# A change to a kernel

A Trainium2 kernel in raw Bass. Each change is traced through the code before it is run; then its result is given, and at the end why.

## The inputs

From the reference program:

~~~python
D_MODEL = 2048
BATCH = 1
SEQ = 256
DEPTH = 2
GRID_W = 64
CTX_LEN = 256
ROPE_THETA = 10000.0
Q_BLOCK = 128
LN_EPS = 1e-6
RMS_EPS = 1e-6
A_HEADS = 8
A_Q_LORA = 768
A_KV_LORA = 512
A_NOPE = 128
A_ROPE = 64
A_V = 128
A_SCALE = (A_NOPE + A_ROPE) ** -0.5
B_HEADS = 8
B_KV_HEADS = 2
B_GROUP = B_HEADS // B_KV_HEADS
B_HEAD_DIM = 128
B_SCALE = B_HEAD_DIM ** -0.5
A_WIDTH = A_HEADS * A_V
B_WIDTH = B_HEADS * B_HEAD_DIM
ATTN_WIDTH = A_WIDTH + B_WIDTH
ATTN_IN = A_Q_LORA + A_KV_LORA + A_ROPE + B_WIDTH + 2 * B_KV_HEADS * B_HEAD_DIM + ATTN_WIDTH
C_EXPAND = 2
C_WIDTH = C_EXPAND * D_MODEL
C_GROUPS = 16
C_GROUP_DIM = C_WIDTH // C_GROUPS
N_EVEN = (DEPTH + 1) // 2
N_ODD = DEPTH // 2
DEEPNORM_ALPHA = (2.0 * DEPTH) ** 0.25
DEEPNORM_BETA = (8.0 * DEPTH) ** -0.25
DEPTH_2 = 1
MIX_WIDTH = D_MODEL
HEAD_DIM = 128
DELTA_WIDTH = MIX_WIDTH // 2
N_DELTA_HEADS = DELTA_WIDTH // HEAD_DIM
DILATED_WIDTH = MIX_WIDTH - DELTA_WIDTH
N_BRANCH = 3
ATTN_BLOCK = 128
def setup_inputs(seed=0):
    out = dict(first_inputs(seed))
    for name, value in second_inputs(seed + 1).items():
        if name != "x":
            out[name + "_2"] = value
    return out
def setup_inputs(seed=0):
    import zlib
    import numpy as np
    out = dict(_drawn_inputs(seed))
    spreads = {}
    factors = {'ctx': 8.0,
     'c_ctx': 4.612,
     'ada_b': 8.0,
     'w_in_attn': 2.682,
     'wq_b': 8.0,
     'q_lora_norm': 8.0,
     'kv_lora_norm': 8.0,
     'wkv_b': 3.773,
     'q_norm_b': 8.0,
     'k_norm_b': 8.0,
     'norm_mix_w_2': 3.936,
     'delta_norm_w_2': 6.729,
     'norm_ffn_w_2': 11.956,
     'norm_final_w_2': 7.927}
    for name, (base, spread) in spreads.items():
        noise = np.random.default_rng([zlib.crc32(name.encode()), seed]).standard_normal(out[name].shape)
        drawn = base * np.exp(spread * noise) if base else spread * noise
        out[name] = __import__('jax').numpy.asarray(drawn.astype(out[name].dtype))
    for name, factor in factors.items():
        out[name] = (out[name] * factor).astype(out[name].dtype)
    return out
~~~

## The kernel

This version passes the check below. Parts that the changes do not touch are left out, as marked.

~~~python
from contextlib import ExitStack
import itertools
import math
import numpy as np
import concourse.bass as bass
from concourse import mybir
F32 = mybir.dt.float32
F32R = mybir.dt.float32r
I32 = mybir.dt.int32
ALU = mybir.AluOpType
ACT = mybir.ActivationFunctionType
AX = mybir.AxisListType
D = 2048
KT = 16
T = 256
UNIT = 2048
SLOTS = 4
HIGH = 3
A_SCALE = (128 + 64) ** -0.5
B_SCALE = 128 ** -0.5
SLAB = 53100
KEEP = 9360
ALPHA = 4.0 ** 0.25
# ... lines 24 to 41 left out
    cols, at, n = {}, [], 0
# ... lines 43 to 49 left out
    return cols, np.ascontiguousarray(np.concatenate(at, axis=1))
def constants():
# ... lines 52 to 67 left out
    base = [("ident", eye), ("ones", np.ones((128, 128))), ("mean", np.full((128, 128), 1.0 / D)),
# ... lines 69 to 80 left out
    up = (p[:, None] <= p[None, :]).astype(np.float32)
# ... lines 82 to 101 left out
class Linear:
    def __init__(self, name, w, kts, segs, outs, split, rows=0):
# ... lines 104 to 108 left out
        self.groups, used = [], 512
        for i, (m, cols) in enumerate(outs):
            if used + cols > 512:
                self.groups.append([])
                used = 0
            self.groups[-1].append((i, m, used, cols))
            used += cols
        self.us = []
def plan():
# ... lines 118 to 147 left out
        for x, base in (("q", 4128), ("k", 4128 + 3072), ("v", 4128 + 6144)):
# ... lines 149 to 171 left out
    for name, n in order:
        L = lin[name]
# ... lines 174 to 178 left out
LIN, UNITS, HEAD = plan()
# ... lines 180 to 185 left out
    for u, (L, k0, k1) in enumerate(UNITS):
# ... lines 187 to 192 left out
def pack_later(inputs):
    w = np.asarray(inputs["ada_w"])
    out = np.empty((len(LATER), 4, 128, 2048), np.float32)
    for n, (layer, blk) in enumerate(LATER):
# ... lines 197 to 199 left out
def pack_columns(inputs):
    return np.ascontiguousarray(np.concatenate(
        [np.asarray(inputs[src], np.float32).reshape(n, 128).T for _, src, n in COLUMNS], axis=1))
def plan_later():
    steps, ends = {}, {}
    first, n = LIN["ckv"].us[0], 0
    wq, oA, fg = LIN[("wq", 0)].us[0], LIN[("oA", 0)].us[0], LIN[("fg", 0, 0)].us[0]
    credit = 0.0
    for u in range(first, len(UNITS)):
# ... lines 209 to 211 left out
        last = LIN[("oA", 3)].us[3]
        while n < 64 and (credit >= 1 or (u == last and n < 48)):
            credit = max(0.0, credit - 1)
            steps.setdefault(u, []).append(n)
            if n % 4 == 3:
                ends.setdefault(min(u + 2, last) if n < 48 else u + 2, []).append(n // 4)
# ... lines 218 to 229 stand in the diff
    def restart(self):
        self.held = {}
    def up(self, sem, *names, by=1):
        self.held[sem] = self.held.get(sem, 0) + by
        for n in names:
            self.value[n] = (sem, self.held[sem])
        return self.handle(sem), by
    def now(self, sem):
        return self.handle(sem), self.held.get(sem, 0)
class Banks:
# ... lines 240 to 244 left out
    def claim(self, ring, name):
        i = self.turn.get(ring, 0)
        self.turn[ring] = i + 1
        b = ring[i % len(ring)]
        before = self.holds.get(b)
        self.holds[b] = name
        self.where[name] = b
        return b, before
# ... lines 253 to 255 left out
class Blank:
    def then_inc(self, sem, n):
        return self
    def wait_ge(self, sem, n):
        return self
    def dma_start(self, *a, **k):
        return self
# ... lines 263 to 266 left out
    def copy(self, *a, **k):
        return self
    def mul(self, *a, **k):
        return self
    def activation(self, *a, **k):
        return self
    def tensor_copy(self, *a, **k):
        return self
    def tensor_tensor(self, *a, **k):
        return self
# ... lines 277 to 292 left out
def program(nc, a, out, cmaps):
    with ExitStack() as ctx:
        made = {}
        def sem(name):
            if name not in made:
                made[name] = ctx.enter_context(nc.semaphore(name))
            return made[name]
        base = -(-nc.sbuf_base // 32) * 32
        ctx.enter_context(nc.sbuf_tensor("slab", [128, SLAB], F32))
        pieces = {}
        def piece(o, n, dt):
            if (o, n, dt) not in pieces:
                name = f"{'r' if dt == F32R else 'f'}_{o}_{n}"
                pieces[(o, n, dt)] = nc.alloc_sbuf_tensor_at(name, [128, n], dt, offset=base + 4 * o)
            return pieces[(o, n, dt)]
# ... lines 308 to 310 left out
        up, now = tally.up, tally.now
        def at(*name):
            if counting[0]:
                return None, 0
            s, v = tally.value[name]
            return sem(s), v
        def ps(*name):
            return psum[banks.where[name]]
        def claim(e, ring, *name):
            b, before = banks.claim(ring, name)
            if before is not None:
                e.wait_ge(*at("out", *before))
# ... lines 323 to 338 left out
            def take(self, *dims):
                return self.place(*dims)[0]
# ... lines 341 to 346 left out
        W = Region(0, UNIT * (SLOTS + HIGH))
        raw = [W.place(UNIT) for _ in range(SLOTS)]
        high = [W.place(UNIT) for _ in range(HIGH)]
        K = Region(W.size, KEEP)
        R = Region(W.size + KEEP, SLAB - KEEP - W.size)
        C = K.const("base")
# ... lines 353 to 358 left out
        def V(name, i=0, n=1):
            return col[:, first_col[name] + i:first_col[name] + i + n]
        cv, cvr = K.take(16, 2), K.place(16, 4)[1]
# ... lines 362 to 364 left out
        end, K.at = K.at, acc_at
        Sst = K.take(8, 128)
        assert K.at <= end
        X = K.take(KT, T)
# ... lines 369 to 371 left out
        cs = K.take(2, T)[0:32, :, :]
        dm = K.take(3, 16)
        ab, alg, dtb = K.take(2, 32), K.take(16), K.take(16)
        gg, bt, tg = K.take(2, 16), K.take(2, 16), K.take(2, 16)
        cum, etot, ecum = K.take(2, 2, 8), K.take(2, 2, 8), K.take(2, 2, 8)
# ... lines 377 to 388 stand in the diff
        qn, qp = qnp[:, 0:8, :], qnp[:, 8:16, :]
        HChi = gate_r
        HCT, HLT = (HChi, HCr), (HLhi, HLr)
        flat_c, flat_l = (v.rearrange("p a b -> p (a b)") for v in (HC, HL))
        kn_ = [v[:, 0:2048].rearrange("p (a b) -> p a b", a=4) for v in (flat_l, flat_c)]
# ... lines 394 to 399 stand in the diff
                    [t2[:, 1024 * i:1024 * i + 1024].rearrange("p (a b) -> p a b", a=4) for i in range(2)])
        probs = [at_place(flat_c[:, 2048:3584], flat_c[:, 0:2048]), at_place(high[0][0][:, 0:1536], high[1][0])]
        R.at = 0
        (Hf, Hlo), Hhi = R.place(KT, T), R.place(KT, T)[1]
        H = (Hhi, Hlo)
# ... lines 405 to 413 left out
        assert R.at <= R.size - UNIT
        R.at = after_H
# ... lines 416 to 425 left out
        R.at = sb_at
        Sb = R.take(3, 768)
        dq, dk, dv = ([R.take(*d) for _ in range(2)] for d in ((6, T), (6, T), (3, 2, 256)))
        mark1, R.at = R.at, mix_at
        Pt, rt = [R.take(6, T)], [R.take(512)]
        assert R.at <= mix_at + 8 * T
        R.at = mark1
# ... lines 433 to 437 left out
        R.at = mark0
# ... lines 439 to 442 left out
        R.at = 0
        gX, gY, gXT, gAT = R.take(4, 512), R.take(4, 512), R.take(4, 512), R.take(4, 512)
        assert R.at == after_H
        R.at = mark1
# ... lines 447 to 449 left out
        R.at = after_H
# ... lines 451 to 457 left out
        v4 = lambda v: v.rearrange("p (a b) -> p a b", a=4)
# ... lines 459 to 461 left out
        def unit_view(buf, u):
            L, k0, k1 = UNITS[u]
            return buf[:, 0:(k1 - k0) * L.width]
        def unit_cut(buf, u):
            L, k0, k1 = UNITS[u]
            return unit_view(buf, u).rearrange("p (k c) -> p k c", k=k1 - k0)
        def first_unit(name):
            return LIN[name].us[0]
        att = [(h, qt) for h in list(range(8, 16)) + list(range(8)) for qt in range(2)]
# ... lines 471 to 480 stand in the diff
                    *up("out_dma", ("out stored",), by=16))
            e.wait_ge(*at("out stored"))
        def mm(e, o, lhsT, rhs, start, stop):
            return e.matmul(o, lhsT, rhs, start=start, stop=stop, skip_group_check=True)
        def pe_unit(e, name, n, held, operands, ready=None):
            L = LIN[name]
            u, k0, k1 = L.us[n], L.cuts[n], L.cuts[n + 1]
            e.wait_ge(*at("lo", u) if L.split else at("landed", u))
            for kt in range(k0, k1):
                for step in (ready(kt) if ready is not None else []):
                    e.wait_ge(*at(*step))
                for q, members in enumerate(L.groups):
                    if kt == 0:
                        held[q] = claim(e, LINS, "lin", name, q)
                    for x, (i, m, off, cols) in enumerate(members):
# ... lines 496 to 508 stand in the diff
                        names.append(("used", u))
                    if names:
                        ins.then_inc(*up("pe_linear", *names))
            for blk in LATER_ENDS.get(u, []):
                pe_later_end(e, blk)
        def pe_linear(e, name, operands, ready=None, side=None, rate=1):
            held = {}
            for n in range(LIN[name].n):
# ... lines 517 to 520 left out
            e.wait_ge(*at("later summed", 4 * n + 3))
            for i in range(4):
                ins = mm(e, o[:, i:i + 1], acc[n % 2][:, i * 128:(i + 1) * 128], ones[:, 0:1], i == 0, True)
            ins.then_inc(*up("pe_ada", ("ps", "later", n)))
        def turn_four(e, o, src, sem_name, *names):
            for j in range(4):
# ... lines 527 to 544 stand in the diff
            for kt in range(4):
                c4r = cvr[:, 4 * n + kt, :]
                mm(e, held[blk][0:4, :], c4r, hi[:, kt, :], n + kt == 0, False)
                ins = mm(e, held[blk][0:2, :], c4r[:, 0:2], lo[:, kt, :], False, n + kt == 6)
            ins.then_inc(*up("pe_linear", ("used", u), *([("ps", "ada", blk)] if n == 3 else [])))
        def pe_ada_turn(e, blk):
            o = claim(e, SIDE, "adaT", blk)
            e.wait_ge(*at("const base"))
            e.wait_ge(*at("out", "ada", blk))
            for i in range(4):
                ins = mm(e, o[:, 2 * i:2 * i + 2], mrow[0:4, i * 128:(i + 1) * 128], C["twice"][0:4, :], i == 0, True)
            ins.then_inc(*up("pe_ada", ("ps", "adaT", blk)))
        def pe_head(e):
            held = {"cq": {}, "qb0": {}, "ckv": {}}
            e.wait_ge(*at("cv split"))
            for s, (name, n) in enumerate(HEAD):
                if name[0] == "ada":
                    pe_ada_unit(e, name[1], n, held)
                elif name == "ckv":
# ... lines 564 to 573 stand in the diff
            o = claim(e, SIDE, "rms", name)
            for i in range(tiles):
                if i % 2 == 0:
                    yield
                e.wait_ge(*at("rms sq", name, i))
                mm(e, o[:, 0:n], ones, tmpA[i % 2][:, 0:n], i == 0, i == tiles - 1).then_inc(
                    *up("pe_norm", ("rms mm", name, i), ("ps", "rms", name)))
        def pe_norms_first(e):
            yield from pe_rms_cols(e, "cq", 6, T)
            yield
            yield
            yield from pe_rms_cols(e, "ckv", 4, 512)
# ... lines 586 to 595 left out
        def pe_apply(e, name, slot, p, hs):
            e.wait_ge(*at("hrs", name))
            o = claim(e, SIDE, "apply", name, p)
            for x, h in enumerate(hs):
# ... lines 600 to 604 left out
        def pe_qk(e):
# ... lines 606 to 609 left out
            for p in range(5):
                if p < 4:
                    pe_apply(e, "qb", 0, p, (2 * p, 2 * p + 1))
                if p > 0:
                    e.wait_ge(*at("applied", "qb", p - 1))
# ... lines 615 to 629 left out
        def pe_attention(e):
            for i in range(NATT + 4):
                if i < NATT:
                    h, qt = att[i]
                    qq = slice(qt * 128, (qt + 1) * 128)
                    if h >= 8:
                        e.wait_ge(*at("roped", ("qb", (h - 8) // 2)))
# ... lines 637 to 766 left out
        def pe_delta(e):
# ... lines 768 to 788 left out
            for dr in range(2):
# ... lines 790 to 817 left out
                for l in range(1, 7):
                    for n in range(4):
                        o = claim(e, ALLB, "Y", dr, l, n)
                        e.wait_ge(*at("L", dr, l, n))
                        e.wait_ge(*at("X", dr, l - 1, n))
# ... lines 823 to 881 left out
        def tensor_program(e):
# ... lines 883 to 962 left out
            for tt in range(2):
                for q in range(4):
                    o = claim(e, SIDE, "fT", tt, q)
                    e.wait_ge(*at("h4", 4 * q + 3))
                    turn_four(e, o, lambda j: Hf[:, 4 * q + j, tt * 128:(tt + 1) * 128], "pe_norm", ("ps", "fT", tt, q))
        ahead_act, ahead_dve = [0], [0]
        def act_hi(e, upto):
# ... lines 970 to 978 stand in the diff
            for n in range(L.n):
                if L.split:
                    act_hi(e, L.us[n] + 2)
                run_on(side, rate[n] if isinstance(rate, list) else rate)
        def act_out(e, name, q, dst, src, *names):
            e.wait_ge(*at("ps", "lin", name, q))
            return e.copy(dst, src(ps("lin", name, q))).then_inc(*up("act_out", ("out", "lin", name, q), *names))
        whole = lambda b: b[:, :]
        pair = lambda b: two(b[:, :])
        def act_const(e, name, view):
            e.dma_start(view["all"], a["const_" + name]).then_inc(*up("const_" + name, ("const " + name,), by=16))
        def act_head(e):
            e.dma_start(col, a["columns"]).then_inc(*up("columns", ("columns",), by=16))
# ... lines 992 to 1038 stand in the diff
            e.activation(rs[:, tt, :], mv[:, tt, 1:2], ACT.Sqrt, bias=eps).then_inc(*up("act_head", ("deviation", tt)))
        def act_normalise(e, tt):
            e.wait_ge(*at("scale", tt))
# ... lines 1042 to 1052 stand in the diff
            e.wait_ge(*at("out", "xh", 3, 3))
            for x in range(4 * q, 4 * q + 4):
                v = HL[:, x, :]
                e.activation(v, v, ACT.Identity, bias=mod[0][:, x, 0:1], scale=mod[0][:, 16 + x, 0:1]).then_inc(*up("act_h"))
            e.wait_ge(*now("act_h"))
            e.copy(HLhi[:, 4 * q:4 * q + 4, :], HL[:, 4 * q:4 * q + 4, :]).then_inc(*up("act_h", ("h hi", q)))
        def act_hc(e, q):
            e.wait_ge(*at("ctx modulated", q))
            e.copy(HChi[:, 4 * q:4 * q + 4, :], HC[:, 4 * q:4 * q + 4, :]).then_inc(*up("act_h", ("hc hi", q)))
        def act_squares(e, kind, name, tiles, tmps, n):
            for i, v in enumerate(tiles):
                if i >= 2:
                    e.wait_ge(*at(kind + " mm", name, i - 2))
                e.activation(tmps[i % 2][:, 0:n], v, ACT.Square).then_inc(*up("act_norm", (kind + " sq", name, i)))
                if i % 2 == 1:
                    yield
        def act_rms_cols(e, name, tiles, n, count):
            yield from act_squares(e, "rms", name, tiles, tmpA, n)
            e.wait_ge(*at("ps", "rms", name))
            if name == "ckv":
                e.wait_ge(*at("rms", "cq", 5))
# ... lines 1074 to 1077 left out
        def act_norms_first(e):
            e.wait_ge(*at("out", "lin", "cq", 2))
            yield from act_rms_cols(e, "cq", [cq[:, i, :] for i in range(6)], T, 768)
            e.wait_ge(*at("out", "lin", "ckv", 3))
# ... lines 1082 to 1087 left out
        def act_qk(e):
# ... lines 1089 to 1093 left out
            e.wait_ge(*at("roped", ("qb", 3)))
# ... lines 1095 to 1098 left out
        def act_attention(e):
            for i in range(NATT + 4):
                if i < NATT:
                    scale = A_SCALE if att[i][0] < 8 else B_SCALE
                    if i == 0:
                        e.wait_ge(*at("used", LIN["kb"].us[1]))
                    if i == 16:
                        e.wait_ge(*at("used", LIN[("gate", 1)].us[3]))
# ... lines 1107 to 1112 left out
                if 0 <= j < NATT:
# ... lines 1114 to 1117 left out
                    e.copy(probs[j // 16][1][(j // 2) % 2][:, :, qt * 128:(qt + 1) * 128], v4(ps("tp", j)[:, :])).then_inc(
                        *up("act_att", ("out", "tp", j)))
                yield
        def act_square_sum(e, name, src, source, tmps, sq, free):
            for q in range(8):
# ... lines 1123 to 1126 left out
                e.activation(two(tmps[q % 2][:, :]), src[:, 2 * q:2 * q + 2, :], ACT.Square).then_inc(*up("act_norm", (name, "sq", q)))
# ... lines 1128 to 1131 left out
        def act_affine(e, name, layer, into):
            for i in range(0, KT, 2):
                e.wait_ge(*at(name, "done", i // 2))
                v = X[:, i, :]
                e.activation(v, v, ACT.Identity, bias=V("ln_b", 16 * layer + i), scale=V("ln_g", 16 * layer + i)).then_inc(
                    *up("act_norm", (into, "in", i)))
        def act_fourier(e, blk):
            half = blk // 4
            for gi in range(2):
# ... lines 1141 to 1143 left out
                e.copy(ac[gi], two(ps("tok", blk, gi)[:, :])).then_inc(*up("act_dft", ("out", "tok", blk, gi)))
            yield
            for gi in range(3):
                if gi < 2:
# ... lines 1148 to 1151 left out
                    e.copy(qs[gi], pq[:, :, 129:T]).then_inc(*up("act_dft", ("q kept", blk, gi)))
                    e.copy(ys[gi][:, :, 0:129:128], pq[:, :, 0:129:128]).then_inc(*up("act_dft", ("ends kept", blk, gi)))
                if gi > 0:
                    i = 4 * (blk % 4) + 2 * (gi - 1)
                    e.wait_ge(*at("fy", blk, gi - 1))
                    e.copy(fyhi[:, i:i + 2, :], fy[:, i:i + 2, :]).then_inc(*up("act_dft", ("fy hi", blk, gi - 1)))
# ... lines 1158 to 1166 left out
        def act_dilated(e, hf):
            for i in range(8):
# ... lines 1169 to 1175 left out
                if 0 <= j < 4:
# ... lines 1177 to 1181 left out
                    e.copy(dst[:, 0:4, qt * 128:(qt + 1) * 128], v4(ps("dt1", hf, j)[:, :])).then_inc(*up("act_dil", ("out", "dt1", hf, j)))
                    e.wait_ge(*at("ps", "dt2", hf, j))
                    e.copy(dst[:, 4:6, qt * 128:(qt + 1) * 128], two(ps("dt2", hf, j)[:, 0:T])).then_inc(
                        *up("act_dil", ("out", "dt2", hf, j)))
                j = i - 4
                if 0 <= j < 4 and j % 2 == 1:
                    hh = j // 2
                    e.wait_ge(*at("ps", "dtv", hf, hh))
                    e.copy(mixed[:, 8 + 2 * hf + hh, :], ps("dtv", hf, hh)[:, 0:T]).then_inc(
                        *up("act_dil", ("out", "dtv", hf, hh), ("mixed", 8 + 2 * hf + hh)))
                yield
        def act_gates(e):
            e.wait_ge(*at("gates landed"))
            e.wait_ge(*at("raw g"))
# ... lines 1196 to 1203 left out
        def act_conv(e):
            for t in range(25):
                if t > 0:
                    e.wait_ge(*at("conv", t - 1))
                    e.activation(qkv[:, t - 1, :], qkv[:, t - 1, :], ACT.Silu).then_inc(*up("act_conv", ("qkv", t - 1)))
                yield
        def act_delta(e):
            for name, slot, g0 in (("dlq", 0, 0), ("dlk", 1, 8)):
                e.wait_ge(*at("qkv", g0 + 7))
# ... lines 1213 to 1218 left out
            for c in range(2):
                for q in range(2):
                    e.wait_ge(*at("ps", "vT", c, q))
                    e.copy(qkv[:, 16 + 4 * q:20 + 4 * q, c * 128:(c + 1) * 128], v4(ps("vT", c, q)[:, :])).then_inc(
# ... lines 1223 to 1262 left out
        def act_ffn(e, b):
# ... lines 1264 to 1267 left out
            e.activation(o0, o0, ACT.Silu).then_inc(*up("act_ffn", ("fsilu", b)))
# ... lines 1269 to 1271 left out
            if half == 1 and b == 11:
                e.wait_ge(*at("used", LIN[("oX", 0, 3)].us[5]))
            e.copy(acthi[:, i:i + 2, :], act[:, i:i + 2, :]).then_inc(*up("act_ffn", ("act hi", b)))
            yield
        def scalar_program(e):
# ... lines 1277 to 1294 left out
            def gate_out(b):
                for q in range(2):
                    i = 4 * b + 2 * q
                    e.wait_ge(*at("ps", "lin", ("gate", b), q))
                    e.activation(gate[:, i:i + 2, :], pair(ps("lin", ("gate", b), q)), ACT.Silu).then_inc(
# ... lines 1300 to 1320 left out
            for q in range(8):
                e.wait_ge(*at("y", 2 * q + 1))
                e.copy(HCr[:, 2 * q:2 * q + 2, :], gate[:, 2 * q:2 * q + 2, :]).then_inc(*up("act_att", ("y hi", q)))
# ... lines 1324 to 1332 left out
            for i in range(KT):
                e.wait_ge(*at("h1 f", i))
                e.copy(Hhi[:, i, :], Hf[:, i, :]).then_inc(*up("act_norm", ("h1 hi", i)))
            side = None
            for half in range(2):
                for b in range(4):
# ... lines 1339 to 1341 left out
                    for q in range(2):
                        i = 4 * b + 2 * q
                        if half == 1 and b + q == 0:
                            e.wait_ge(*at("used", LIN[("oF", 0, 3)].us[3]))
                        e.wait_ge(*at("ps", "lin", ("fg", half, b), q))
                        e.activation(fy[:, i:i + 2, :], pair(ps("lin", ("fg", half, b), q)), ACT.Silu).then_inc(
# ... lines 1348 to 1362 left out
            e.dma_start(pos_i, a["positions_2"][0, :].partition_broadcast(32)).then_inc(*up("positions", ("positions",), by=16))
# ... lines 1364 to 1366 left out
            for i in range(KT):
                e.wait_ge(*at("h2 f", i))
                e.copy(Hhi[:, i, :], Hf[:, i, :]).then_inc(*up("act_norm", ("h2 hi", i)))
# ... lines 1370 to 1400 left out
            for b in range(2):
                act_units(e, ("z", b), conv)
                for q in range(2):
                    i = 4 * b + 2 * q
                    e.wait_ge(*at("ps", "lin", ("z", b), q))
                    e.activation(z[:, i:i + 2, :], pair(ps("lin", ("z", b), q)), ACT.Silu).then_inc(
# ... lines 1407 to 1411 left out
            act_square_sum(e, "rms ffn", X, lambda q: [("x2", 2 * q + 1)], tmpX, sqX, None)
            act_hi(e, first_unit(("ff", 0)) + 2)
            for i in range(KT):
                e.wait_ge(*at("h3 f", i))
                e.copy(Hhi[:, i, :], Hf[:, i, :]).then_inc(*up("act_norm", ("h3 hi", i)))
            side = None
            for half in range(2):
                for b in range(11 * half, 11 * half + 11):
                    act_units(e, ("ff", b), side)
                    for q in range(2):
# ... lines 1422 to 1424 left out
                        act_out(e, ("ff", b), q, cst[n % 4][:, :], whole)
# ... lines 1426 to 1429 left out
            act_square_sum(e, "rms fin", X, lambda q: [("x4", 2 * q + 1)], tmpX, sqX, ("h3 f", 15))
            for tt in range(2):
                for q in range(4):
                    e.wait_ge(*at("ps", "fT", tt, q))
                    e.copy(osb[4 * tt + q], ps("fT", tt, q)[:, :]).then_inc(
                        *up("act_norm", ("out", "fT", tt, q), ("stored row", 4 * tt + q)))
        def dve_lo(e, upto):
# ... lines 1437 to 1444 stand in the diff
                dve_later(e, n)
            for blk in LATER_ENDS.get(u, []):
                dve_later_end(e, blk)
        def dve_units(e, name, side=None, rate=1):
            L = LIN[name]
            for n in range(L.n):
                if L.split:
                    dve_lo(e, L.us[n] + 2)
                dve_after(e, L.us[n])
                run_on(side, rate[n] if isinstance(rate, list) else rate)
        def dve_later(e, n):
            j = (n // 4) % 2
            o = acc[j]
            e.wait_ge(*at("own landed", n))
            for kt in range(4):
                s = cv[:, 4 * (n % 4) + kt, 0:1]
                if n % 4 + kt == 0:
                    e.wait_ge(*(at("ps", "later", n // 4 - 2) if n >= 8 else at("cv")))
# ... lines 1463 to 1467 left out
        def dve_mod_end(e, layer, blk, n, src, *names):
            bias = V("ada_b", 48 * layer + 4 * blk, 4).unsqueeze(2).to_broadcast([128, 4, n])
            m = mod[layer][:, 4 * blk:4 * blk + 4, 0:n]
            e.tensor_tensor(m, src[:, 0:4 * n].rearrange("p (m n) -> p m n", n=n), bias, ALU.add).then_inc(
# ... lines 1472 to 1478 left out
        def dve_moments(e, tt):
            e.wait_ge(*at("x landed", tt))
            for g in range(4):
                e.bn_stats(st[:, tt, g, :], srcs[tt][:, g * 512:(g + 1) * 512]).then_inc(*up("dve_head"))
            e.wait_ge(*now("dve_head"))
            e.bn_aggr(mv[:, tt, :], st[:, tt, :, :]).then_inc(*up("dve_head", ("moments", tt)))
        def dve_scale(e, tt):
            e.wait_ge(*at("deviation", tt))
            e.reciprocal(rs[:, tt, :], rs[:, tt, :]).then_inc(*up("dve_head"))
            e.wait_ge(*now("dve_head"))
            e.scalar_tensor_tensor(nb[:, tt, :], mv[:, tt, 0:1], -1.0, rs[:, tt, :], ALU.mult, ALU.mult).then_inc(
                *up("dve_head", ("scale", tt)))
        def dve_head(e):
# ... lines 1492 to 1513 stand in the diff
            v = slice(4 * q, 4 * q + 4)
            e.tensor_tensor(HLr[:, v, :], HL[:, v, :], HLhi[:, v, :].bitcast(F32), ALU.subtract).then_inc(*up("dve_h", ("h", q)))
        def dve_hc_modulate(e, q):
            e.wait_ge(*at("out", "xh", 1, 3))
            e.wait_ge(*now("dve_mod"))
            for x in range(4 * q, 4 * q + 4):
                v = HC[:, x, :]
                e.tensor_scalar(v, v, mod[0][:, 16 + x, 1:2], mod[0][:, x, 1:2], ALU.mult, ALU.add).then_inc(
                    *up("dve_h", ("ctx modulated", q)))
        def dve_hc(e, q):
            e.wait_ge(*at("hc hi", q))
            v = slice(4 * q, 4 * q + 4)
            e.tensor_tensor(HCr[:, v, :], HC[:, v, :], HChi[:, v, :].bitcast(F32), ALU.subtract).then_inc(*up("dve_h", ("hc", q)))
        def dve_rms_cols(e, name, tiles, n, gain):
# ... lines 1528 to 1533 left out
            for i, v in enumerate(tiles):
                e.scalar_tensor_tensor(v, v, V(gain, i), sqA[:, 0:n], ALU.mult, ALU.mult).then_inc(*up("dve_norm", ("rms", name, i)))
            yield
        def dve_norms_first(e):
            yield from dve_rms_cols(e, "cq", [cq[:, i, :] for i in range(6)], T, "q_lora")
# ... lines 1539 to 1583 left out
        def dve_attention(e):
            for i in range(NATT + 4):
                if i < NATT:
                    scale = A_SCALE if att[i][0] < 8 else B_SCALE
                    e.wait_ge(*at("ps", "sc", i))
                    e.tensor_reduce(mx[:, 0, i:i + 1], ps("sc", i)[:, :], AX.X, ALU.max).then_inc(*up("dve_att"))
# ... lines 1590 to 1606 left out
        def dve_out(e, name, layer, col0, into):
            L = LIN[name]
# ... lines 1609 to 1623 left out
        def dve_layer_norm(e, name, src, dst, sq):
            e.wait_ge(*at("ps", "mean", name))
            for q in range(8):
                e.tensor_tensor(dst[:, 2 * q:2 * q + 2, :], src[:, 2 * q:2 * q + 2, :], rows2(ps("mean", name)[:, 0:T]),
                                ALU.subtract).then_inc(*up("dve_norm", (name, "cen", q), ("out", "mean", name)))
# ... lines 1629 to 1636 left out
        def dve_affine(e, name, layer, into):
            for i in range(1, KT, 2):
                e.wait_ge(*at(name, "done", i // 2))
                v = X[:, i, :]
                e.tensor_scalar(v, v, V("ln_g", 16 * layer + i), V("ln_b", 16 * layer + i), ALU.mult, ALU.add).then_inc(
                    *up("dve_norm", (into, "in", i)))
        def dve_split_H(e, name):
            for i in range(KT):
                e.wait_ge(*at(name + " hi", i))
                e.tensor_tensor(Hlo[:, i, :], Hf[:, i, :], Hhi[:, i, :].bitcast(F32), ALU.subtract).then_inc(*up("dve_norm", (name, i)))
        def dve_rms(e, name, gain, sq, h):
            dve_rstd(e, name, sq)
            for i in range(KT):
                e.scalar_tensor_tensor(Hf[:, i, :], X[:, i, :], V(gain, i), sq[:, 0:T], ALU.mult, ALU.mult).then_inc(
                    *up("dve_norm", (h, i)))
        def dve_fourier(e, blk):
            half = blk // 4
            yield
            for gi in range(3):
                if gi > 0:
                    i = 4 * (blk % 4) + 2 * (gi - 1)
                    e.wait_ge(*at("fy hi", blk, gi - 1))
                    e.tensor_tensor(fylo[:, i:i + 2, :], fy[:, i:i + 2, :], fyhi[:, i:i + 2, :].bitcast(F32), ALU.subtract).then_inc(
                        *up("dve_dft", ("fy split", half, 2 * (blk % 4) + gi - 1)))
                if gi < 2:
# ... lines 1662 to 1664 left out
                    e.tensor_tensor(Y[:, :, 1:128], pq[:, :, 1:128], Q, ALU.subtract).then_inc(*up("dve_dft"))
# ... lines 1666 to 1757 left out
        def dve_taps(e, o, s, tap, width, sem_name, *names):
            r = width // 2
            ins = e.tensor_scalar(o, s, tap(r), None, ALU.mult)
            for j in range(width):
# ... lines 1762 to 1766 left out
                lo, hi = max(0, -d), T - max(0, d)
# ... lines 1768 to 1777 left out
        def dve_delta(e):
# ... lines 1779 to 1792 left out
            for dr in range(2):
# ... lines 1794 to 1828 left out
                for l in range(1, 7):
                    for n in range(4):
# ... lines 1831 to 1835 left out
                        if l < 6:
                            e.tensor_tensor(gX[:, n, :], gX[:, n, :], ps("dX", dr, l, n)[:, :], ALU.subtract).then_inc(
# ... lines 1838 to 1845 left out
                for n, (c, hf) in enumerate(grp):
# ... lines 1847 to 1851 left out
                    if n < 2:
                        e.tensor_tensor(v4(R4), vv, c4(bv), ALU.mult).then_inc(*up("dve_delta", ("rhs", dr, n)))
                    else:
                        e.wait_ge(*at("ps", "kS", dr, n))
                        e.tensor_tensor(v4(R4), v4(ps("kS", dr, n)[:, :]), c4(ecum[:, dr, c, 4 * hf:4 * hf + 4]), ALU.mult).then_inc(
                            *up("dve_delta", ("out", "kS", dr, n)))
                        e.wait_ge(*now("dve_delta"))
                        e.tensor_tensor(v4(R4), vv, v4(R4), ALU.subtract).then_inc(*up("dve_delta"))
                        e.wait_ge(*now("dve_delta"))
                        e.tensor_tensor(v4(R4), v4(R4), c4(bv), ALU.mult).then_inc(*up("dve_delta", ("rhs", dr, n)))
                if dr == 1:
                    for n, (c, hf) in enumerate(grp):
# ... lines 1864 to 1866 left out
                        e.tensor_tensor(dst, v4(ps("o", dr, n)[:, :]), dst, ALU.add).then_inc(*up("dve_delta", ("out", "o", dr, n)))
# ... lines 1868 to 1875 left out
            for q in (4, 5, 6, 7, 0, 1, 2, 3):
                e.wait_ge(*at("mix hi", q))
                e.tensor_tensor(mixlo[:, 2 * q:2 * q + 2, :], mixed[:, 2 * q:2 * q + 2, :], Hhi[:, 2 * q:2 * q + 2, :].bitcast(F32),
                                ALU.subtract).then_inc(*up("dve_delta", ("mix split", q)))
        def dve_ffn(e, b):
# ... lines 1881 to 1890 left out
            if b == 11:
                e.wait_ge(*at("used", LIN[("oX", 0, 3)].us[5]))
# ... lines 1893 to 1896 left out
            e.wait_ge(*at("act hi", b))
            e.tensor_tensor(actlo[:, i:i + 2, :], v, acthi[:, i:i + 2, :].bitcast(F32), ALU.subtract).then_inc(
                *up("dve_ffn", ("act split", half, b % 11)))
            yield
        def vector_program(e):
# ... lines 1902 to 1916 left out
            for p in range(4):
# ... lines 1918 to 1921 left out
                for i in range(2):
                    e.wait_ge(*at("used", LIN[("gate", 1)].us[3]))
# ... lines 1924 to 1931 left out
            for q in range(8):
                e.wait_ge(*at("y hi", q))
                e.tensor_tensor(gate_r[:, 2 * q:2 * q + 2, :], gate[:, 2 * q:2 * q + 2, :], HCr[:, 2 * q:2 * q + 2, :].bitcast(F32),
                                ALU.subtract).then_inc(*up("dve_att", ("y split", q)))
            e.wait_ge(*at("X in"))
# ... lines 1937 to 1950 left out
            e.tensor_scalar(X[:, :, :], X[:, :, :], ALPHA, None, ALU.mult).then_inc(*up("dve_out"))
# ... lines 1952 to 1992 left out
            dve_lo(e, first_unit(("ff", 0)) + 2)
# ... lines 1994 to 2001 left out
                    dve_units(e, ("oX", half, b), side, [1, 1, 1, 1, 1, 1])
                    side = None
                    dve_out(e, ("oX", half, b), None, 0, ("x4",) if half else ("x3",))
            dve_rms(e, "rms fin", "fin", sqX, "h4")
        def gpsimd_program(e):
            for n in range(64):
# ... lines 2008 to 2014 stand in the diff
            for hf in range(4):
                for x, buf in (("q", dq), ("k", dk)):
                    for br in range(3):
                        v = buf[hf % 2][0:32, 2 * br:2 * br + 2, :]
                        e.wait_ge(*at("sine", 1))
# ... lines 2020 to 2027 left out
            for dr in range(2):
                tri, lev = ec["upto" if dr == 0 else "from"], "f" if dr == 0 else "b"
                for m in range(4):
                    G = v4(gG[:, m, :])
                    e.wait_ge(*at("exp G", dr, m))
                    e.tensor_tensor(G, G, b4(tri), ALU.mult).then_inc(*up("pool_delta", ("masked G", dr, m)))
                for l in range(7):
                    for m in range(4):
# ... lines 2036 to 2038 left out
                        e.tensor_tensor(v4(gL[:, m, :]), v4(gAT[:, m, :]), b4(ec[f"{lev}{l}"]), ALU.mult).then_inc(
# ... lines 2040 to 2081 left out
~~~

## The check

Each version is built for the chip and then run in the instruction-level simulator with its race detector on. The run must end, and the outputs must be finite and agree with the reference within bounds. A version can fail by a data race, a semaphore race, a deadlock, NaN or inf, wrong values, a read of memory that it has not written, or a refusal by the build. The simulator fills memory that was never written with NaN and refuses most reads of bytes that still belong to an earlier tile.

## Change 1, to the kernel above

~~~diff
--- before.py
+++ after.py
@@ -218,12 +218,23 @@
             n += 1
     return steps, ends
 LATER_STEPS, LATER_ENDS = plan_later()
-MOMENT_SLOT = {1: 2, 2: 3, 5: 0, 6: 1}
-NORM_SLOT = {5: 2, 6: 3, 9: 0, 10: 1}
-TURN_SLOT = {6: 2, 7: 3, 11: 0, 12: 1}
+RAW_OF = [u % 6 if u < len(HEAD) - 4 else u % SLOTS for u in range(len(UNITS))]
+HIGH_OF = [u % 4 if u < len(HEAD) - 4 else u % HIGH for u in range(len(UNITS))]
+def before(of):
+    last, out = {}, []
+    for u, b in enumerate(of):
+        out.append(last.get(b))
+        last[b] = u
+    return out
+RAW_BEFORE, HIGH_BEFORE = before(RAW_OF), before(HIGH_OF)
+MOMENT_SLOT = {2: 2, 3: 3, 6: 0, 7: 1}
+NORM_SLOT = {5: 2, 7: 3, 10: 0, 11: 1}
+TURN_SLOT = {3: ("xT", 2, 0), 4: ("xT", 2, 2), 5: ("xT", 3, 0), 6: ("xT", 3, 2), 7: ("xh", 2, 0), 8: ("xh", 2, 2),
+             9: ("xh", 3, 0), 10: ("xh", 3, 2), 12: ("xh", 0, 0), 13: ("xh", 0, 2), 14: ("xh", 1, 0), 15: ("xh", 1, 2)}
 ADA_SLOT = {s + 1: name[1] for s, (name, n) in enumerate(HEAD) if name[0] == "ada" and n == 3}
 LAST_BLOCK = dict(zip((4, 1, 5, 2, 6, 3, 7), (0, 4, 1, 5, 2, 6, 3)))
-LAT_SLOT = {s: blk - 4 for s, blk in ADA_SLOT.items() if blk >= 4}
+H_SLOT = {12: 0, 17: 1, 28: 2, 39: 3}
+CTX_SLOT = {20: 0, 23: 1, 32: 2, 41: 3}
 class Tally:
     def __init__(self, handle):
         self.handle, self.held, self.value = handle, {}, {}
@@ -377,12 +388,14 @@
         (HC, HCr), (HL, HLr) = R.place(KT, T), R.place(KT, T)
         mark = R.at
         xt, ct = R.take(2, D), R.take(2, D)
-        mrow = R.take(512)
         R.at = (R.size - UNIT) // 8 * 8
+        raw.append((piece(R.base + R.at, UNIT, F32), piece(R.base + R.at, UNIT, F32R)))
         own = R.take(4, 512)
         R.at = mark
         gate, gate_r = R.place(KT, T)
         cq, ckv, kpe = R.take(6, T), R.take(4, 512), R.take(512)
+        high.append((piece(R.base + R.at, UNIT, F32), piece(R.base + R.at, UNIT, F32R)))
+        raw.insert(4, (piece(R.base + R.at + UNIT, UNIT, F32), piece(R.base + R.at + UNIT, UNIT, F32R)))
         qb, kb, vb = R.take(8, T), R.take(2, 512), R.take(4, T)
         fc = R.const("first")
         qnp, HLhi = R.place(KT, T)
@@ -394,6 +407,7 @@
         va_ = [v[:, 2048:4096].rearrange("p (a b) -> p a b", a=4) for v in (flat_l, flat_c)]
         tmpA = [R.take(512) for _ in range(2)]
         sqA = R.take(512)
+        mrow = tmpA[0]
         assert R.at <= R.size - UNIT
         def at_place(p3, t2):
             return (p3.rearrange("p (a b) -> p a b", a=3),
@@ -471,10 +485,10 @@
         NATT = len(att)
         def sync_program(e):
             for u, (L, k0, k1) in enumerate(UNITS):
-                if u >= SLOTS:
-                    e.wait_ge(*at("used", u - SLOTS))
+                if RAW_BEFORE[u] is not None:
+                    e.wait_ge(*at("used", RAW_BEFORE[u]))
                 src = a["units"][OFFSETS[u]:OFFSETS[u + 1]].rearrange("(p c) -> p c", p=128)
-                e.dma_start(unit_view(raw[u % SLOTS][0], u), src).then_inc(*up(f"w_slot{u % SLOTS}", ("landed", u), by=16))
+                e.dma_start(unit_view(raw[RAW_OF[u]][0], u), src).then_inc(*up(f"w_slot{RAW_OF[u]}", ("landed", u), by=16))
             for i in range(8):
                 e.wait_ge(*at("stored row", i))
                 e.dma_start(out[0, (i // 4) * 128:(i // 4 + 1) * 128, (i % 4) * 512:(i % 4 + 1) * 512], osb[i]).then_inc(
@@ -496,13 +510,13 @@
                         o = held[q][0:m, off:off + cols]
                         first, last = kt == 0 and x == 0, kt == L.kts - 1
                         if L.split:
-                            hi = unit_cut(high[u % HIGH][1], u)[:, kt - k0, :]
-                            lo = unit_cut(raw[u % SLOTS][1], u)[:, kt - k0, :]
+                            hi = unit_cut(high[HIGH_OF[u]][1], u)[:, kt - k0, :]
+                            lo = unit_cut(raw[RAW_OF[u]][1], u)[:, kt - k0, :]
                             mm(e, o, *operands(kt, i, hi, 0), first, False)
                             mm(e, o, *operands(kt, i, hi, 1), False, False)
                             ins = mm(e, o, *operands(kt, i, lo, 0), False, last)
                         else:
-                            w = unit_cut(raw[u % SLOTS][0], u)[:, kt - k0, :]
+                            w = unit_cut(raw[RAW_OF[u]][0], u)[:, kt - k0, :]
                             ins = mm(e, o, *operands(kt, i, w), first, last)
                     names = [("ps", "lin", name, q)] if kt == L.kts - 1 else []
                     if kt == k1 - 1 and q == len(L.groups) - 1:
@@ -527,18 +541,18 @@
                 ins = e.transpose(o[:, j * 128:(j + 1) * 128], src(j), ident)
             return ins.then_inc(*up(sem_name, *names))
         srcs = [ct[:, 0, :], ct[:, 1, :], xt[:, 0, :], xt[:, 1, :]]
-        def pe_turn_x(e, kind, tt):
+        def pe_turn_x(e, kind, tt, g0):
             if kind == "xT":
                 e.wait_ge(*at("const base"))
                 e.wait_ge(*at("x landed", tt))
             else:
                 e.wait_ge(*at("normed", tt))
-            for g in range(4):
+            for g in (g0, g0 + 1):
                 o = claim(e, LINS, kind, tt, g)
                 turn_four(e, o, lambda j: srcs[tt][:, (4 * g + j) * 128:(4 * g + j + 1) * 128], "pe_head", ("ps", kind, tt, g))
         def pe_ada_unit(e, blk, n, held):
             u = LIN[("ada", blk)].us[n]
-            hi, lo = unit_cut(high[u % HIGH][1], u), unit_cut(raw[u % SLOTS][1], u)
+            hi, lo = unit_cut(high[HIGH_OF[u]][1], u), unit_cut(raw[RAW_OF[u]][1], u)
             if n == 0:
                 held[blk] = claim(e, SIDE, "ada", blk)
             e.wait_ge(*at("lo", u))
@@ -564,10 +578,8 @@
                     pe_unit(e, name, n, held[name], both, lambda kt: [("hc", kt // 4)] if kt % 4 == 0 else [])
                 else:
                     pe_unit(e, name, n, held[name], plain, lambda kt: [("h", kt // 4)])
-                if s in (2, 3):
-                    pe_turn_x(e, "xT", s)
                 if s in TURN_SLOT:
-                    pe_turn_x(e, "xh", TURN_SLOT[s])
+                    pe_turn_x(e, *TURN_SLOT[s])
                 if s in ADA_SLOT:
                     pe_ada_turn(e, ADA_SLOT[s])
         def pe_rms_cols(e, name, tiles, n):
@@ -970,9 +982,9 @@
             for u in range(ahead_act[0], min(upto + 1, len(UNITS))):
                 if UNITS[u][0].split:
                     e.wait_ge(*at("landed", u))
-                    if u >= HIGH:
-                        e.wait_ge(*at("used", u - HIGH))
-                    e.copy(unit_view(high[u % HIGH][1], u), unit_view(raw[u % SLOTS][0], u)).then_inc(*up("w_hi", ("hi", u)))
+                    if HIGH_BEFORE[u] is not None:
+                        e.wait_ge(*at("used", HIGH_BEFORE[u]))
+                    e.copy(unit_view(high[HIGH_OF[u]][1], u), unit_view(raw[RAW_OF[u]][0], u)).then_inc(*up("w_hi", ("hi", u)))
             ahead_act[0] = max(ahead_act[0], upto + 1)
         def act_units(e, name, side=None, rate=1):
             L = LIN[name]
@@ -992,47 +1004,54 @@
             for t in range(2):
                 e.dma_start(xt[:, t, :], a["x"][0, t * 128:(t + 1) * 128, :]).then_inc(*up(f"x_in{t}", ("x landed", 2 + t), by=16))
             act_const(e, "base", C)
-            for t in range(2):
-                e.dma_start(ct[:, t, :], a["ctx"][0, t * 128:(t + 1) * 128, :]).then_inc(*up(f"ctx_in{t}", ("x landed", t), by=16))
+            e.wait_ge(*at("columns"))
+            e.activation(cv[:, :, 0], V("c", 0, 16), ACT.Silu).then_inc(*up("act_head", ("cv0",)))
+            e.activation(cv[:, :, 1], V("c_ctx", 0, 16), ACT.Silu).then_inc(*up("act_head", ("cv",)))
+            e.wait_ge(*now("act_head"))
+            e.copy(cvr[:, :, 0:2], cv).then_inc(*up("act_head", ("cv hi",)))
+            for s, (name, n) in enumerate(HEAD):
+                late = s in (38, 39, 40)
+                if not late:
+                    act_hi(e, s + (3 if s < 44 else 2))
+                act_head_side(e, s)
+                if late:
+                    act_hi(e, s + (3 if s < 44 else 2))
+        def act_more_loads(e):
             act_const(e, "first", fc)
             for n, d in enumerate(("fwd", "bwd")):
                 e.dma_start(alg[:, 8 * n:8 * n + 8], a[f"a_log_{d}_2"][0, :].partition_broadcast(128)).then_inc(
                     *up("gates_in", ("gates landed",), by=16))
                 e.dma_start(dtb[:, 8 * n:8 * n + 8], a[f"dt_bias_{d}_2"][0, :].partition_broadcast(128)).then_inc(
                     *up("gates_in", ("gates landed",), by=16))
-            e.wait_ge(*at("columns"))
-            e.activation(cv[:, :, 0], V("c", 0, 16), ACT.Silu).then_inc(*up("act_head", ("cv0",)))
-            e.activation(cv[:, :, 1], V("c_ctx", 0, 16), ACT.Silu).then_inc(*up("act_head", ("cv",)))
-            e.wait_ge(*now("act_head"))
-            e.copy(cvr[:, :, 0:2], cv).then_inc(*up("act_head", ("cv hi",)))
-            for s, (name, n) in enumerate(HEAD):
-                act_hi(e, s + 2)
-                if s - 1 in (2, 3):
-                    for g in range(4):
-                        e.wait_ge(*at("ps", "xT", s - 1, g))
-                        e.mul(X[:, 4 * g:4 * g + 4, (s - 3) * 128:(s - 2) * 128], v4(ps("xT", s - 1, g)[:, :]), ALPHA).then_inc(
-                            *up("act_head", ("out", "xT", s - 1, g), ("X in",)))
-                if s in NORM_SLOT:
-                    act_normalise(e, NORM_SLOT[s])
-                if s - 1 in MOMENT_SLOT:
-                    act_deviation(e, MOMENT_SLOT[s - 1])
-                if s - 1 in TURN_SLOT:
-                    act_turned(e, TURN_SLOT[s - 1])
-                if s in ADA_SLOT:
-                    blk = ADA_SLOT[s]
-                    if blk in LAST_BLOCK:
-                        e.wait_ge(*at("ps", "adaT", LAST_BLOCK[blk]))
-                    e.wait_ge(*at("ps", "ada", blk))
-                    e.copy(mrow[0:4, :], ps("ada", blk)[0:4, :]).then_inc(*up("act_head", ("out", "ada", blk)))
-                if s == LIN["ckv"].us[0]:
-                    for q in range(3):
-                        act_out(e, "cq", q, cq[:, 2 * q:2 * q + 2, :], pair)
-                    for q in range(2):
-                        act_out(e, "qb0", q, qb[:, 2 * q:2 * q + 2, :], pair)
-                if s - 2 in LAT_SLOT:
-                    act_h(e, LAT_SLOT[s - 2])
-                if s - 5 in LAT_SLOT:
-                    act_hc(e, LAT_SLOT[s - 5])
+        def act_head_side(e, s):
+            if s == 2:
+                for t in range(2):
+                    e.dma_start(ct[:, t, :], a["ctx"][0, t * 128:(t + 1) * 128, :]).then_inc(*up(f"ctx_in{t}", ("x landed", t), by=16))
+            if s == 36:
+                act_more_loads(e)
+            if s - 1 in TURN_SLOT:
+                kind, tt, g0 = TURN_SLOT[s - 1]
+                for g in (g0, g0 + 1):
+                    act_turned(e, kind, tt, g)
+            if s in NORM_SLOT:
+                act_normalise(e, NORM_SLOT[s])
+            if s - 1 in MOMENT_SLOT:
+                act_deviation(e, MOMENT_SLOT[s - 1])
+            if s in ADA_SLOT:
+                blk = ADA_SLOT[s]
+                if blk in LAST_BLOCK:
+                    e.wait_ge(*at("ps", "adaT", LAST_BLOCK[blk]))
+                e.wait_ge(*at("ps", "ada", blk))
+                e.copy(mrow[0:4, :], ps("ada", blk)[0:4, :]).then_inc(*up("act_head", ("out", "ada", blk)))
+            if s == LIN["ckv"].us[0]:
+                for q in range(3):
+                    act_out(e, "cq", q, cq[:, 2 * q:2 * q + 2, :], pair)
+                for q in range(2):
+                    act_out(e, "qb0", q, qb[:, 2 * q:2 * q + 2, :], pair)
+            if s in H_SLOT:
+                act_h(e, H_SLOT[s])
+            if s - 1 in CTX_SLOT:
+                act_hc(e, CTX_SLOT[s - 1])
         def act_deviation(e, tt):
             e.wait_ge(*at("moments", tt))
             e.wait_ge(*at("const base"))
@@ -1042,11 +1061,13 @@
             if tt >= 2:
                 e.wait_ge(*at("ps", "xT", tt, 3))
             e.activation(srcs[tt], srcs[tt], ACT.Identity, bias=nb[:, tt, :], scale=rs[:, tt, :]).then_inc(*up("act_head", ("normed", tt)))
-        def act_turned(e, tt):
-            for g in range(4):
-                e.wait_ge(*at("ps", "xh", tt, g))
-                e.copy((HC, HL)[tt // 2][:, 4 * g:4 * g + 4, (tt % 2) * 128:(tt % 2 + 1) * 128], v4(ps("xh", tt, g)[:, :])).then_inc(
-                    *up("act_head", ("out", "xh", tt, g)))
+        def act_turned(e, kind, tt, g):
+            e.wait_ge(*at("ps", kind, tt, g))
+            o = v4(ps(kind, tt, g)[:, :])
+            if kind == "xT":
+                e.mul(X[:, 4 * g:4 * g + 4, (tt - 2) * 128:(tt - 1) * 128], o, ALPHA).then_inc(*up("act_head", ("out", kind, tt, g), ("X in",)))
+            else:
+                e.copy((HC, HL)[tt // 2][:, 4 * g:4 * g + 4, (tt % 2) * 128:(tt % 2 + 1) * 128], o).then_inc(*up("act_head", ("out", kind, tt, g)))
         def act_h(e, q):
             e.wait_ge(*at("mod", 0, q))
             e.wait_ge(*at("mod", 0, 4 + q))
@@ -1437,8 +1458,8 @@
             for u in range(ahead_dve[0], min(upto + 1, len(UNITS))):
                 if UNITS[u][0].split:
                     e.wait_ge(*at("hi", u))
-                    e.tensor_tensor(unit_view(raw[u % SLOTS][1], u), unit_view(raw[u % SLOTS][0], u),
-                                    unit_view(high[u % HIGH][1], u).bitcast(F32), ALU.subtract).then_inc(*up("w_lo", ("lo", u)))
+                    e.tensor_tensor(unit_view(raw[RAW_OF[u]][1], u), unit_view(raw[RAW_OF[u]][0], u),
+                                    unit_view(high[HIGH_OF[u]][1], u).bitcast(F32), ALU.subtract).then_inc(*up("w_lo", ("lo", u)))
             ahead_dve[0] = max(ahead_dve[0], upto + 1)
         def dve_after(e, u):
             for n in LATER_STEPS.get(u, []):
@@ -1492,22 +1513,26 @@
             e.wait_ge(*at("cv hi"))
             e.tensor_tensor(cvr[:, :, 2:4], cv, cvr[:, :, 0:2].bitcast(F32), ALU.subtract).then_inc(*up("dve_head", ("cv split",)))
             for s, (name, n) in enumerate(HEAD):
-                dve_lo(e, s + 2)
+                late = s in (38, 39, 40)
+                if not late:
+                    dve_lo(e, s + (3 if s < 44 else 2))
                 if s in MOMENT_SLOT:
                     dve_moments(e, MOMENT_SLOT[s])
                 if s - 2 in MOMENT_SLOT:
                     dve_scale(e, MOMENT_SLOT[s - 2])
-                if s - 1 in ADA_SLOT:
-                    blk = ADA_SLOT[s - 1]
+                if s in ADA_SLOT:
+                    blk = ADA_SLOT[s]
                     e.wait_ge(*at("columns"))
                     e.wait_ge(*at("ps", "adaT", blk))
                     dve_mod_end(e, 0, blk, 2, ps("adaT", blk), ("out", "adaT", blk))
-                if s - 3 in LAT_SLOT:
-                    dve_h(e, LAT_SLOT[s - 3])
-                if s - 4 in LAT_SLOT:
-                    dve_hc_modulate(e, LAT_SLOT[s - 4])
-                if s - 6 in LAT_SLOT:
-                    dve_hc(e, LAT_SLOT[s - 6])
+                if s - 1 in H_SLOT:
+                    dve_h(e, H_SLOT[s - 1])
+                if s in CTX_SLOT:
+                    dve_hc_modulate(e, CTX_SLOT[s])
+                if s - 2 in CTX_SLOT:
+                    dve_hc(e, CTX_SLOT[s - 2])
+                if late:
+                    dve_lo(e, s + (3 if s < 44 else 2))
                 dve_after(e, s)
         def dve_h(e, q):
             e.wait_ge(*at("h hi", q))
@@ -2008,7 +2033,7 @@
                 if n > 0:
                     e.wait_ge(*at("later summed", n - 1))
                 else:
-                    e.wait_ge(*at("hi", LIN["qb0"].us[3]))
+                    e.wait_ge(*at("used", max(u for u in range(len(HEAD) - 4) if RAW_OF[u] == 5)))
                 e.dma_start(own, a["later"][n // 4, n % 4].rearrange("p (k c) -> p k c", k=4)).then_inc(
                     *up("own_slot", ("own landed", n), by=16))
             n = 0
~~~

### Trace

1. Hunks in order.
   - Tables: `RAW_OF`/`HIGH_OF` use 6 raw and 4 high buffers for `u < len(HEAD) - 4`, then 4 and 3; `before` gives each buffer's previous user. Moment, norm, turn, h and ctx slots are new.
   - Layout: raw 5 lies on `own`, high 3 and raw 4 lie after `kpe`, and `mrow` becomes `tmpA[0]`.
   - Sync: `used` waits and `w_slot` semaphores follow the tables.
   - PE: unit views follow the tables, and turns go two banks at a time.
   - ACT: look-ahead 3, `ct` loads at s=2, the other loads at s=36, side work moved to `act_head_side`.
   - DVE: the same look-ahead, with the mod end moved to `s in ADA_SLOT`.
   - GpSimd: the first `own` load waits on `used`.

2. Size of HEAD. UNIT is 2048 and there are 16 k-tiles. Eight ada blocks of 4 give 32 units; cq at width 768 (2 k-tiles each) gives 8; qb0 at 512 gives 4; ckv at 512 gives 4. The total is 48, so the switch falls at 44, matching `s < 44`. The order inside HEAD is in left-out lines. H slots 12, 17, 28, 39 fit ada in 0–15, then three plain units and eight ada units twice, then six plain units at 38–43, then ckv at 44–47.

3. List order of the buffers. `raw.append(...)` makes index 4 the `own` bytes; `raw.insert(4, ...)` then pushes them to 5. So raw 4 is the piece at `R.at + UNIT` and raw 5 is `own`. The GpSimd wait selects `RAW_OF[u] == 5`, whose last u is 41, so the pairing is right.

4. Bytes shared. From `mark`: `xt` takes 4096 words and `ct` 4096. Re-laid, `gate` takes 4096, and cq 1536 + ckv 2048 + kpe 512 take 4096. High 3 therefore starts at mark+8192, which is exactly `qb` (2048), and raw 4 is `kb` 1024 plus `vb` 1024. Neither touches `xt`, `ct` or `fc`. The old `mrow` sat at mark+8192 and has moved away. Space shrinks, and R.base = 14336+9360 = 23696 is a multiple of 8.

5. Are the DMAs into raw ordered? Units 0–5 need no wait; unit 6 waits `used 0`. At the switch, unit 44 takes raw 0 (before: 42), 45 raw 1 (43), 46 raw 2 (38), 47 raw 3 (39), 48 raw 0 (44). Each `used` follows `lo`, hence `hi` and `landed`, so no two loads on one `w_slot` are in flight together. This respects the Trainium skill's DMA page, which asks for one semaphore per in-flight slot.

6. High buffers: unit 4 waits `used 0`; 44 takes slot 2 (before 42), 45 slot 0 (40), 46 slot 1 (41), 47 slot 2 (44), 48 slot 0 (45). The PE waits `lo`, so `used` also covers DVE's read of high. These slots close.

7. Does look-ahead 3 deadlock? ACT step s runs `act_hi(s+3)`, waiting `used s-1`. Unit s-1 needs `lo s-1`, which DVE issued at step s-4, and PE side work through s-2. At an ada slot, ACT's copy needs unit s-1, PE's turn follows unit s, and DVE then waits `adaT` at step s, after its `dve_lo(s+3)`. `hi s+3` needs only `used s-1`. There is no cycle.

8. Norm chain. Moments of tt=2 at DVE 2, deviation at ACT 3, scale at DVE 4, normalise at ACT 5, which also needs `xT 2,3` from PE step 4; xh turns at PE 7 and 8. For tt=3: 3, 4, 5, ACT 7 (xT at PE 6), PE 9 and 10. For tt=0: 6, 7, 8, 10, PE 12 and 13. For tt=1: 7, 8, 9, 11, PE 14 and 15. Each turned bank is drained one ACT step later, before the two-bank ring can starve. `ct` loads are issued at ACT 2, and DVE 6 waits `x landed`.

9. Could the plain units stall? `act_h(0)` at 12 follows `xh 3,3` drained at 11 and mod 4 at DVE 8; `dve_h(0)` is at 13, and the first plain unit is near 16. `act_h(3)` at 39 needs mod 3 from DVE 34 and mod 7 from DVE 38. There the late form puts side work first: DVE 38 waits adaT before `dve_lo(41)`, and PE 38 needs only `lo 38` from DVE 35. `dve_h(3)` at DVE 40 precedes unit 41. Then ACT 41's `act_hi(44)` waits `used 42`, whose `lo` came from DVE 39. The chain runs, provided HEAD has the order in step 2.

10. Does ckv stall on banks? PE unit 44 may need cq's banks, drained by ACT's step 44 side work. By then `act_hi` reaches only 46, which step 43 already covered with `used 41`. Unit 47's wait on `used 44` comes at ACT 45, after the drain. This is where the drop to 2 matters. ctx is ready too: modulate at DVE 41, hi at ACT 42, lo at DVE 43.

11. Does the qb0 copy overwrite high 3 while unit 43 is read? ACT first waits for all cq groups, then `("ps", "lin", "qb0", q)`. If 43 is cq, it is finished. If 43 is qb0, group 0's signal comes before group 1's last matmuls, which read k-tile 3, columns 1792–2047; the copy writes columns 0–511, whose k-tile 0 reads came earlier in the PE's in-order stream. The tensor engine page states that matmuls start and complete in program order. Group 1's copy waits for the last one. The bytes are disjoint or ordered.

12. kb/vb over raw 4: last head user 40, while kb and vb are filled from later units' PSUM, behind it on the PE. `own`: GpSimd waits `used 41`, available well before `dve_later` at 45, so it cannot hang.

13. `mrow` as `tmpA[0]`: the last adaT matmul reads it at PE step 38. The squares that refill it run after ACT waited for cq's groups, issued later on the PE. Rows 0–3 are written by the ACT copy before each read, and reuse waits on `LAST_BLOCK`'s adaT.

14. HChi is `gate_r`, on `xt`. Its first write is at ACT 21; the last `xt` reads are the PE turns at 10, whose results ACT awaited at 11. cq on `ct` is written at 44, long after the tt=1 turns drained at 16.

15. Loads moved to s=36: `fc` has bytes of its own, and its name `const first` and `gates landed` keep their waits. The four gate DMAs share one semaphore; printed `act_gates` waits for `gates landed`, the full count. DVE's mod end reads PSUM and writes SBUF as before, only earlier.

16. Forecast. The riskiest access is ACT's write of `qb` over high 3, closed by the cq and qb0 `ps` waits and the column ranges in step 11. The next is the 6-to-4 buffer switch, closed by `RAW_BEFORE`/`HIGH_BEFORE`. The remaining doubt is the unseen HEAD order and other uses of the moved buffers. A pass is expected.

Verdict before the run: it passes the check (chance of passing: 82 in 100).

### Result

The version passed the check. It also gave the right result on a Trainium2 chip.

## Why change 1 passed

A near version deadlocked:

~~~text
DeadlockException: Deadlock detected!
simulate(): machine quiescent with 48 timeline(s) still parked — deadlock:
  core 0 I-1259: parked on SemWait { wait: SyncWait { sync_type: semaphore, id: 119, ant_name: Some("act_out"), wait_mode: sem_ge_imm, wait_value: Some(1), wait_reg: None }, receive_overhead_ns: 29 }
  core 0 I-1278: parked on DeviceAc
~~~

From that version to this one:

~~~diff
--- before.py
+++ after.py
@@ -1013,8 +1013,8 @@
                 late = s in (38, 39, 40)
                 if not late:
-                    act_hi(e, s + 3)
+                    act_hi(e, s + (3 if s < 44 else 2))
                 act_head_side(e, s)
                 if late:
-                    act_hi(e, s + 3)
+                    act_hi(e, s + (3 if s < 44 else 2))
         def act_more_loads(e):
             act_const(e, "first", fc)
@@ -1516,5 +1516,5 @@
                 late = s in (38, 39, 40)
                 if not late:
-                    dve_lo(e, s + 3)
+                    dve_lo(e, s + (3 if s < 44 else 2))
                 if s in MOMENT_SLOT:
                     dve_moments(e, MOMENT_SLOT[s])
@@ -1533,5 +1533,5 @@
                     dve_hc(e, CTX_SLOT[s - 2])
                 if late:
-                    dve_lo(e, s + 3)
+                    dve_lo(e, s + (3 if s < 44 else 2))
                 dve_after(e, s)
         def dve_h(e, q):
~~~

The fragile place is the hand-over to ckv, whose `us[0]` is unit 44 by step 2's count. cq and qb0 hold five PSUM groups until ACT drains them in `if s == LIN["ckv"].us[0]:`. The PE claims banks from the same `LINS` ring for ckv's four groups at its first k-tile. The five undrained groups fill the five banks of `LINS`, so the first of the four more wanted already has to wait.

High slots drop from four to three at unit 44, so `HIGH_BEFORE[47]` is 44. The near version ran `act_hi(e, s + 3)` before `act_head_side(e, s)`. At step 44 ACT therefore waited for `used` 44 ahead of the cq copies. Unit 44 could not finish without a bank those copies free. The message shows an instruction parked on `act_out` >= 1. That is the value given by the first cq copy, so the parked instruction is likely the PE's claim; the message names no engine.

`act_hi(e, s + (3 if s < 44 else 2))` makes step 44 ask only for unit 46. Step 43 already covered that, and its slot waits for unit 41. Unit 47's wait moves to step 45, after the drain. The DVE line shortens in step. The rule comes from the code: an engine must not wait on a unit that still needs a bank only the engine's own later instructions free.

The trace in hindsight. Step 10 decided it, with the right numbers: 46 waits for 41, and 47 waits for 44 one step after the drain. Step 16 nevertheless ranked the `qb` write over high 3 as riskiest.

Step 4: "Space shrinks" is false. `mrow` lay over bytes re-laid after `R.at = mark`, so the total checked after `sqA` is unchanged.

Step 7: "waiting `used s-1`" fails at steps 41, 42 and 43, which wait for 42, 40 and 41. Its "after its `dve_lo(s+3)`" is false at slot 38, where `late` puts the `adaT` wait first, as step 9 says.

Step 8: "the two-bank ring" is false for `LINS`; five cq and qb0 groups stay undrained until step 44, so it needs at least five banks.

Steps 2, 9, 10, 12, 13 and 14 rested on a guessed HEAD order. The pass settles the doubt left in step 16 for this build.

To carry over. When a look-ahead is deepened and the buffer count drops part-way, compute each unit's previous slot user at the switch, and check that no engine waits for that user before its own copies that free the PSUM banks the user needs.
